# Rework of the start-up phase: RMS-norm chains split for the first rows, row-by-row transposes for both halves, and a moved key copy

A Trainium2 kernel in raw Bass, reviewed for correctness before it was run.

## The reference

~~~python
import math
import jax, jax.numpy as jnp
from jax import lax
import numpy as np
D_MODEL = 1024
BATCH = 1
SEQ = 1024
DEPTH = 1
HEAD_DIM = 64
N_HEADS_A = 8
N_HEADS_B = 4
N_HEADS_MEM = 4
W_A = N_HEADS_A * HEAD_DIM
W_B = N_HEADS_B * HEAD_DIM
W_M = N_HEADS_MEM * HEAD_DIM
MIX_WIDTH = W_A + W_B + W_M
DILATED_PATTERNS = ((128, 1), (512, 4), (2048, 16))
N_IDX_HEADS = 8
IDX_DIM = 64
TOPK_MAX = 256
N_MEM = 256
Q_BLOCK = 128
RMS_EPS = 1e-6
SPLIT_SIZES = (W_A, W_A, W_A, W_B, HEAD_DIM, HEAD_DIM, W_M, MIX_WIDTH,
               N_IDX_HEADS * IDX_DIM, IDX_DIM, N_IDX_HEADS)
IN_COLS = W_A * 3 + W_B + 2 * HEAD_DIM + W_M + MIX_WIDTH + N_IDX_HEADS * IDX_DIM + IDX_DIM + N_IDX_HEADS
kernel_name = "hybrid_dilated_dsa_memory_block"
def rms_norm(x, g):
    x32 = x.astype(jnp.float32)
    y = x32 * lax.rsqrt(jnp.mean(x32 * x32, axis=-1, keepdims=True) + RMS_EPS)
    return (y * g.astype(jnp.float32)).astype(x.dtype)
def alibi_slopes(n):
    return 2.0 ** (-8.0 * jnp.arange(1, n + 1, dtype=jnp.float32) / n)
def dilated_band_attention(q, k, v, slopes, window, dilation):
    B, T, H, Dh = q.shape
    band = window // dilation
    n = T // dilation
    nb = -(-n // band)
    n_pad = nb * band
    def to_sub(a):
        a = a.reshape(B, n, dilation, H, Dh).transpose(0, 2, 3, 1, 4)
        a = jnp.pad(a, ((0, 0), (0, 0), (0, 0), (0, n_pad - n), (0, 0)))
        return a.reshape(B, dilation, H, nb, band, Dh)
    def with_prev(a):
        prev = jnp.pad(a, ((0, 0), (0, 0), (0, 0), (1, 0), (0, 0), (0, 0)))[:, :, :, :-1]
        return jnp.concatenate([prev, a], axis=4)
    qs = to_sub(q)
    kb = with_prev(to_sub(k))
    vb = with_prev(to_sub(v))
    s = jnp.einsum('brhnqc,brhnkc->brhnqk', qs, kb).astype(jnp.float32) * (Dh ** -0.5)
    qi = jnp.arange(band)[:, None]
    ki = jnp.arange(2 * band)[None, :]
    dist = band + qi - ki
    blk = jnp.arange(nb)[:, None, None]
    valid = (dist >= 0) & (dist <= band) & (blk * band + ki - band >= 0)
    bias = -slopes[:, None, None, None] * (dist * dilation).astype(jnp.float32)[None, None]
    s = jnp.where(valid, s + bias, -jnp.inf)
    m = jnp.max(s, axis=-1, keepdims=True)
    p = jnp.exp(s - m)
    l = jnp.sum(p, axis=-1, keepdims=True)
    o = jnp.einsum('brhnqk,brhnkc->brhnqc', p.astype(vb.dtype), vb).astype(jnp.float32) / l
    lse = (m + jnp.log(l))[..., 0]
    o = o.reshape(B, dilation, H, n_pad, Dh)[:, :, :, :n].transpose(0, 3, 1, 2, 4).reshape(B, T, H, Dh)
    lse = lse.reshape(B, dilation, H, n_pad)[..., :n].transpose(0, 3, 1, 2).reshape(B, T, H)
    return o, lse
def dilated_mixture_attention(q, k, v, slopes):
    outs, lses = [], []
    for window, dilation in DILATED_PATTERNS:
        o, lse = dilated_band_attention(q, k, v, slopes, window, dilation)
        outs.append(o)
        lses.append(lse)
    wts = jax.nn.softmax(jnp.stack(lses, axis=0), axis=0)
    return jnp.sum(wts[..., None] * jnp.stack(outs, axis=0), axis=0)
def dsa_attention(qB, kB, vB, qI, kI, wI, slopes):
    B, T, H, Dh = qB.shape
    k_sel = min(TOPK_MAX, T // 4)
    nblk = T // Q_BLOCK
    pos = jnp.arange(T)
    def blocks(a):
        return a.reshape(B, nblk, Q_BLOCK, *a.shape[2:]).swapaxes(0, 1)
    def one_block(args):
        qb, qib, wib, tq = args
        logits = jnp.einsum('bqhc,bsc->bqhs', qib, kI).astype(jnp.float32) * (IDX_DIM ** -0.5)
        score = jnp.einsum('bqh,bqhs->bqs', wib.astype(jnp.float32) * (N_IDX_HEADS ** -0.5),
                           jax.nn.relu(logits))
        causal = pos[None, :] <= tq[:, None]
        score = jnp.where(causal, score, -jnp.inf)
        _, idx = lax.top_k(score, k_sel)
        gather = jax.vmap(lambda kv, ii: kv[ii])
        k_g = gather(kB, idx)
        v_g = gather(vB, idx)
        s = jnp.einsum('bqhc,bqkc->bhqk', qb, k_g).astype(jnp.float32) * (Dh ** -0.5)
        dist = (tq[:, None] - idx).astype(jnp.float32)
        s = s - slopes[None, :, None, None] * dist[:, None]
        admissible = (idx <= tq[:, None])[:, None]
        s = jnp.where(admissible, s, -jnp.inf)
        p = jax.nn.softmax(s, axis=-1)
        return jnp.einsum('bhqk,bqkc->bqhc', p.astype(v_g.dtype), v_g)
    out = lax.map(one_block, (blocks(qB), blocks(qI), blocks(wI), pos.reshape(nblk, Q_BLOCK)))
    return out.swapaxes(0, 1).reshape(B, T, H, Dh)
def memory_attention(q, k, v):
    s = jnp.einsum('bthc,bmhc->bhtm', q, k).astype(jnp.float32) * (q.shape[-1] ** -0.5)
    p = jax.nn.softmax(s, axis=-1)
    return jnp.einsum('bhtm,bmhc->bthc', p.astype(v.dtype), v)
def setup_inputs(seed: int = 0) -> dict:
    key = jax.random.key(seed)
    ks = jax.random.split(key, 8)
    f32 = jnp.float32
    x = jax.random.normal(ks[0], (BATCH, SEQ, D_MODEL), f32)
    mem = jax.random.normal(ks[1], (BATCH, N_MEM, D_MODEL), f32)
    g_in = 1.0 + 0.01 * jax.random.normal(ks[2], (DEPTH, D_MODEL), f32)
    g_mem = 1.0 + 0.01 * jax.random.normal(ks[3], (DEPTH, D_MODEL), f32)
    w_in = jax.random.normal(ks[4], (DEPTH, D_MODEL, IN_COLS), f32) * (D_MODEL ** -0.5)
    w_mem_kv = jax.random.normal(ks[5], (DEPTH, D_MODEL, 2 * W_M), f32) * (D_MODEL ** -0.5)
    w_out = jax.random.normal(ks[6], (DEPTH, MIX_WIDTH, D_MODEL), f32) * (MIX_WIDTH ** -0.5)
    g_final = 1.0 + 0.01 * jax.random.normal(ks[7], (D_MODEL,), f32)
    return {"x": x, "mem": mem, "g_in": g_in, "g_mem": g_mem, "w_in": w_in,
            "w_mem_kv": w_mem_kv, "w_out": w_out, "g_final": g_final}
def reference(x, mem, g_in, g_mem, w_in, w_mem_kv, w_out, g_final):
    B, T, _ = x.shape
    split_points = np.cumsum(np.array(SPLIT_SIZES))[:-1].tolist()
    slopes_a = alibi_slopes(N_HEADS_A)
    slopes_b = alibi_slopes(N_HEADS_B)
    for layer in range(DEPTH):
        h = rms_norm(x, g_in[layer])
        proj = h @ w_in[layer]
        qA, kA, vA, qB, kB, vB, qM, gate, qI, kI, wI = jnp.split(proj, split_points, axis=-1)
        qA = qA.reshape(B, T, N_HEADS_A, HEAD_DIM)
        kA = kA.reshape(B, T, N_HEADS_A, HEAD_DIM)
        vA = vA.reshape(B, T, N_HEADS_A, HEAD_DIM)
        qB = qB.reshape(B, T, N_HEADS_B, HEAD_DIM)
        qM = qM.reshape(B, T, N_HEADS_MEM, HEAD_DIM)
        qI = qI.reshape(B, T, N_IDX_HEADS, IDX_DIM)
        mem_n = rms_norm(mem, g_mem[layer])
        kvM = mem_n @ w_mem_kv[layer]
        kM, vM = jnp.split(kvM, 2, axis=-1)
        kM = kM.reshape(B, -1, N_HEADS_MEM, HEAD_DIM)
        vM = vM.reshape(B, -1, N_HEADS_MEM, HEAD_DIM)
        oA = dilated_mixture_attention(qA, kA, vA, slopes_a)
        oB = dsa_attention(qB, kB, vB, qI, kI, wI, slopes_b)
        oM = memory_attention(qM, kM, vM)
        o = jnp.concatenate([oA.astype(x.dtype).reshape(B, T, W_A),
                             oB.astype(x.dtype).reshape(B, T, W_B),
                             oM.astype(x.dtype).reshape(B, T, W_M)], axis=-1)
        o = o * jax.nn.silu(gate)
        x = x + o @ w_out[layer]
    return rms_norm(x, g_final)
_drawn_inputs = setup_inputs
def setup_inputs(seed=0):
    import zlib
    import numpy as np
    out = dict(_drawn_inputs(seed))
    spreads = {}
    factors = {'g_in': 4.214, 'g_mem': 8.0, 'g_final': 5.722}
    for name, (base, spread) in spreads.items():
        noise = np.random.default_rng([zlib.crc32(name.encode()), seed]).standard_normal(out[name].shape)
        drawn = base * np.exp(spread * noise) if base else spread * noise
        out[name] = __import__('jax').numpy.asarray(drawn.astype(out[name].dtype))
    for name, factor in factors.items():
        out[name] = (out[name] * factor).astype(out[name].dtype)
    return out
~~~

## The kernel before

This version passed the check below.

Parts that the change does not touch are left out, as marked.

~~~python
import math
from contextlib import ExitStack
import numpy as np
import concourse.bass as bass
from concourse import mybir
F32 = mybir.dt.float32
F32R = mybir.dt.float32r
ALU = mybir.AluOpType
ACT = mybir.ActivationFunctionType
AX_X = mybir.AxisListType.X
P = 128
T = 1024
D = 1024
KD = D // P
NT = T // P
N_MEM = 256
MT = N_MEM // P
DH = 64
HALF = 512
H_A, H_B, H_M, H_I = 8, 4, 4, 8
TOPK = 256
FIRST_TOPK = TOPK // P
EPS = 1e-6
BIG = 1e30
C_QA, C_KA, C_VA = 0, 512, 1024
C_QB = 1536
C_KB = C_QB + H_B * DH
C_VB = C_KB + DH
C_QM = C_VB + DH
C_GATE = C_QM + H_M * DH
C_QI = C_GATE + 1024
C_KI = C_QI + H_I * DH
C_WI = C_KI + DH
PAIRS = [("M", 0, 6), ("A", 0, 0), ("A", 1, 1), ("A", 2, 2), ("A", 3, 3), ("B", 0, 4), ("B", 1, 5), ("M", 1, 7)]
NP = len(PAIRS)
STEPS = NP * NT
GATES_WITH = {NP - 3: [NP - 3, NP - 1], NP - 1: []}
# ... lines 38 to 56 left out
W_TILES = w_tiles()
W_OF = {(what, p): n for n, (what, p, _) in enumerate(W_TILES)}
N_W = len(W_TILES)
PRE_W = W_OF["q", 0] + 1
SLOT = {"k": 0, "kvB": 0, "gate": 2, "v": 4, "q": 6}
Q_SLOT = [0] * (NP - 1) + [2]
# ... lines 63 to 66 left out
ENDING = {0: (("gate", NP - 2), 0), 1: (("q", NP - 1), 0), 3: (("gate", NP - 2), 1), 5: (("q", NP - 1), 1)}
LAST_GATE_AT = [(NP - 3, 4), (NP - 3, 5)]
# ... lines 69 to 79 left out
LAST_A = NP - 4
LAST_A_QUERIES = [5, 7]
OPENED = {(LAST_A, 4), (LAST_A, 6), (NP - 2, 4)}
# ... lines 83 to 102 left out
WO_AT = {STEPS - NT - 6: [0], STEPS - NT - 4: [1, 2], STEPS - NT - 3: [3], STEPS - NT - 2: [4, 5], STEPS - NT - 1: [6, 7]}
WO_ROOM = [0, 1, 2, 3, 4, 0, 1, 2]
MIXED_ROOM = [3, 2]
OUT_TILES = [4, 5, 6, 7, 0, 1, 2, 3]
OUT_UNITS = [(t, b) for t in OUT_TILES for b in range(2)]
LATE = [4, 5, 6, 7]
FILL_OUT = {STEPS - 8: (None, None, (4, 0)), STEPS: (None, None, (3, 1))}
for _n in range(7):
    FILL_OUT[STEPS - 7 + _n] = (OUT_UNITS[2 * _n + 1], None, OUT_UNITS[2 * _n + 2])
LENT_OUT = [u for u in OUT_UNITS if u[1] == 0]
EARLY_ROWS = [0, 1, 2]
SHARED_ROWS = [3, 4]
LAST_ROWS = [5, 6, 7]
MIX_AT = {STEPS - NT - 1: [0], STEPS - NT: [1], STEPS - 7: [2], STEPS - 6: [3],
          STEPS - 5: [4], STEPS - 4: [5], STEPS - 3: [6], STEPS - 2: [7]}
PART_AT = {STEPS - NT - 3: (NP - 2, 0), STEPS - NT: (NP - 2, 1), STEPS - 4: (NP - 1, 0), STEPS: (NP - 1, 1)}
PARTS = list(PART_AT.values())
PART_SLOT = {NP - 2: 6, NP - 1: 4}
# ... lines 121 to 135 left out
V_TURNS = [v_turn_of_step(s) for s in range(STEPS) if v_turn_of_step(s)]
def v_turns_before(p, b):
    return V_TURNS.index((p, b))
IDX_TILES = list(range(FIRST_TOPK, NT))
PAIRS_I = H_I // 2
IDX_UNITS = [(i, 2 * j + a) for j in range(PAIRS_I) for a in range(2) for i in IDX_TILES]
PER_PAIR = 2 * len(IDX_TILES)
HELD_UNITS = 2
X_OFF = {i: sum(P * (q + 1) for q in range(FIRST_TOPK, i)) for i in IDX_TILES}
X_COLS = sum(P * (q + 1) for q in IDX_TILES)
K_SLOT = [2, 4]
ROUNDS = TOPK // 8
HALVINGS = 12
NEVER = -3e38
PORTIONS = HALVINGS + 5
CHOICE_SPANS = [5, 5, 5, 6, 6, 7]
# ... lines 152 to 165 left out
CHOICE_AT, SETTLED_AT = choice_plan()
def idx_schedule(uses):
    out = []
    for j in range(PAIRS_I):
# ... lines 170 to 182 left out
def build_program(nc, x, mem, g_in, g_mem, w_in, w_mem, w_out, g_final, dist_tab, a_tab, out):
    with ExitStack() as ctx:
        def sb(name, shape, dt=F32):
            return ctx.enter_context(nc.sbuf_tensor(name, shape, dt))
        def sem(name):
            return ctx.enter_context(nc.semaphore(name))
# ... lines 189 to 203 left out
        mixed_dram = nc.dram_tensor("mixed_scratch", (NP - 2, P, T), F32, kind="Internal").ap()
# ... lines 205 to 244 left out
        s_ps = [ctx.enter_context(nc.psum_tensor(f"s_ps{a}", [P, T], F32)) for a in range(2)]
        pt_both = ctx.enter_context(nc.psum_tensor("pt_ps", [P, 2, 4, P], F32))
        pt_ps = [pt_both[:, a, :, :] for a in range(2)]
        idx_ps = [s_ps[0][:, :], s_ps[1][:, :], pt_both[:, :, :, :].rearrange("p a b c -> p (a b c)")]
        o_ps = ctx.enter_context(nc.psum_tensor("o_ps", [P, HALF], F32))
        j_ps = ctx.enter_context(nc.psum_tensor("j_ps", [P, HALF], F32))
# ... lines 251 to 372 left out
        def wait_evacuated(eng, m):
            eng.wait_ge(j_free, m + 1)
            if splits(m + 1):
                eng.wait_ge(j_split, splits(m + 1))
# ... lines 377 to 382 left out
        def _(sp):
# ... lines 384 to 393 left out
            def load_rows(r):
                sp.dma_start(x_raw[r], x_t[r] if r < NT else mem_t[r - NT]).then_inc(x_in[r], 16)
            def load_wm(w):
                if w >= 2:
# ... lines 398 to 409 left out
            load_wm(1)
            sp.wait_ge(turned, 2 * KD)
            sp.dma_start(dist[:, :], dist_tab).then_inc(consts_in, 16)
            for w in range(3, PRE_W + 1):
# ... lines 414 to 422 left out
            def store_mixed(p, g):
                cut = slice(HALF * g, HALF * g + HALF)
                sp.wait_ge(og_ready, 2 * p + g + 1)
                sp.dma_start(mixed_dram[p][:, cut], gates(p)[:, cut]).then_inc(og_stored[g], 16)
            def wait_wo_used(n):
                for q in rooms_before(n):
# ... lines 429 to 506 left out
        def _(pool):
            pool.memset(ident[:, :], 0.0).then_inc(ident_ready, 1)
            pool.wait_ge(ident_ready, 1)
            pool.affine_select(out=ident[:, :], in_=ident[:, :], compare_op=ALU.not_equal, fill=1.0, base=0,
# ... lines 511 to 530 left out
            def part_lo(s):
# ... lines 532 to 534 left out
                pool.tensor_tensor(qk[:, PART_SLOT[p] + 1, tokens], gates(p)[:, tokens],
                                   qk[:, PART_SLOT[p], tokens].bitcast(F32), ALU.subtract).then_inc(part_lo_ready, 1)
            pool.wait_ge(x_ready, NT // 2 - 1)
            for w in range(PRE_W + 1):
                split_lo(w)
# ... lines 540 to 544 left out
            for s in range(STEPS):
                p, i = pair_of_step(s)
                if s in SETTLED_AT:
# ... lines 548 to 554 left out
                    pool.tensor_scalar(x_slice(t), picked[:, n - 1::-1], -2e38, BIG,
                                       ALU.is_le, ALU.mult).then_inc(half_mask, 1)
                    masks += 1
                    pool.wait_ge(half_mask, masks)
# ... lines 559 to 573 left out
            for t in SHARED_ROWS:
                pool.wait_ge(ysq_ready, t + 1)
                pool.tensor_tensor(y_rows[t], y_rows[t], gf_row, ALU.mult).then_inc(y_gained, 1)
        @block.scalar
        def _(act):
            junk = prob[:, 0, 0, :]
            squares = [0]
            def square_sum(r):
                act.wait_ge(x_in[r], 16)
                if squares[0]:
                    act.wait_ge(squares_ready, squares[0])
                squares[0] += 1
                act.activation(junk, x_raw[r], ACT.Square, accum_out=stat[:, 0, r:r + 1]).then_inc(squares_ready, 1)
            roots = [0]
            def root(a, b):
                act.wait_ge(var_ready, roots[0] + 1)
                roots[0] += 1
                act.activation(stat[:, 2, a:b], stat[:, 1, a:b], ACT.Sqrt).then_inc(root_ready, 1)
            def split_hi(w):
                if w == 1:
                    act.wait_ge(w_second_in, 16)
                else:
                    act.wait_ge(w_in_sem, 16 * sum(len(W_TILES[q][2]) for q in range(w + 1) if q != 1))
                if w >= 2:
                    act.wait_ge(j_done, projected(w - 2))
                n = width(w)
                act.activation(w_hl[:, w % 2, 0, :, 0:n], raw_of(w)[:, :, 0:n], ACT.Copy).then_inc(w_hi_ready, 1)
            def evacuate(m):
                kind, w, b = uses[m]
                bank = bank_of(m)
                act.wait_ge(j_done, m + 1)
                cut = slice(HALF * b, HALF * b + HALF)
                if kind == "mem":
                    dst = km[:, w, 0, :] if w < 2 else vmT[:, w - 2, :]
                    last = act.activation(dst, bank[:, 0:N_MEM], ACT.Copy)
                elif kind == "memturn":
                    last = act.activation(v_m[:, :, :], bank[:, :].rearrange("p (t f) -> p t f", t=MT), ACT.Copy)
                elif kind == "wturn":
                    last = act.activation(w_i[:, :, :], bank[:, 0:NT * H_I].rearrange("p (t c) -> p t c", t=NT),
                                          ACT.Copy, scale=float(H_I) ** -0.5)
                else:
                    what, p, _ = W_TILES[w]
                    if what in ("v", "kvB") and b == 1:
                        act.wait_ge(v_turned, v_turns_before(p, 1))
                    if what in ("kIwI", "kvB"):
                        act.activation(kk_b[0:DH, 0, cut], bank[0:DH, :], ACT.Copy)
                        n = H_I if what == "kIwI" else DH
                        dst = w_iT[b] if what == "kIwI" else vT[0:n, :]
                        last = act.activation(dst, bank[DH:DH + n, :], ACT.Copy)
                    elif what == "qI":
                        at = first_token(m)
                        cut = slice(HALF * b + at, HALF * b + HALF)
                        act.activation(q_i[0:DH, 2 * p, cut], bank[0:DH, at:], ACT.Copy, scale=DH ** -0.5)
                        last = act.activation(q_i[DH:P, 2 * p + 1, cut], bank[DH:P, at:], ACT.Copy, scale=DH ** -0.5)
                    elif what == "k":
                        last = act.activation(qk[:, K_SLOT[p % 2], cut], bank[:, :], ACT.Copy)
                    elif what == "v":
                        last = act.activation(vT[:, :], bank[:, :], ACT.Copy)
                    elif what == "q" and PAIRS[p][0] != "B":
                        last = act.activation(qk[:, Q_SLOT[p], cut], bank[:, :], ACT.Copy, scale=query_scale(p, 0))
                    elif what == "q":
                        for a in range(2):
                            rows = slice(DH * a, DH * a + DH)
                            last = act.activation(qk[rows, Q_SLOT[p], cut], bank[rows, :], ACT.Copy,
                                                  scale=query_scale(p, a))
                    else:
                        if p == NP - 1:
                            act.wait_ge(pv_done, CHUNK0[(NP - 3) * NT])
                        elif p >= 1:
                            act.wait_ge(og_stored[b], 16 * p)
                        last = act.activation(gates(p)[:, cut], bank[:, :], ACT.Copy)
                last.then_inc(j_free, 1)
                if m in key_uses:
                    act.wait_ge(j_free, m + 1)
                    act.activation(kk_b[DH:P, 0, cut], kk_b[0:DH, 0, cut].bitcast(F32), ACT.Copy).then_inc(k_copied, 1)
                if kind == "w" and W_TILES[w][0] == "gate" and b == 1:
                    act.wait_ge(j_free, m + 1)
                    act.activation(gates(W_TILES[w][1]), gates(W_TILES[w][1]), ACT.Silu).then_inc(gate_ready, 1)
            def high(v):
                half, k = v // KD, v % KD
                act.wait_ge(turned, v + 1)
                act.activation(h_hi[:, k, HALF * half:HALF * half + HALF], turn_banks[v % 6], ACT.Copy,
                               scale=g_cols[:, k:k + 1]).then_inc(hi_ready, 1)
            def keep_mem(k):
                act.wait_ge(mem_turned, k // 2 + 1)
                cut = slice(N_MEM * (k % 2), N_MEM * (k % 2) + N_MEM)
                act.activation(memT[:, k, :], turn_banks[k // 2][:, cut], ACT.Copy,
                               scale=g_cols[:, KD + k:KD + k + 1]).then_inc(mem_ready, 1)
            act.wait_ge(eight_ready, 1 + HALVINGS + 1)
            act.activation(stat[:, 2, 0:1], rungs[:, 0, 0:1], ACT.Sqrt).then_inc(root_ready, 1)
            def scale_row(r, chain):
                act.wait_ge(x_inverse, chain)
                act.activation(x_raw[r], x_raw[r], ACT.Copy, scale=stat[:, 3, r:r + 1]).then_inc(x_scaled, 1)
            square_sum(0)
            square_sum(2)
            square_sum(3)
            root(0, 4)
            split_hi(0)
            scale_row(3, 1)
            split_hi(1)
            act.wait_ge(g_ready, 1)
            for v in range(KD):
                high(v)
            square_sum(4)
            square_sum(6)
            root(4, 8)
            evacuate(0)
            scale_row(7, 2)
            for v in range(KD, 2 * KD):
                high(v)
            evacuate(1)
            square_sum(NT)
            square_sum(NT + 1)
            root(NT, NT + MT)
            evacuate(2)
            split_hi(2)
            evacuate(3)
            for k in range(KD):
                keep_mem(k)
            split_hi(3)
            evacuate(4)
            for what, n, k in idx_schedule(uses):
                if what == "unit":
                    i, _ = IDX_UNITS[n]
                    act.wait_ge(idx_scored, n + 1)
                    if n >= 4:
# ... lines 700 to 702 left out
                elif k == KD - 1:
                    evacuate(n)
                    if uses[n][0] == "w" and uses[n][2] == 1:
                        split_hi(uses[n][1] + 2)
            m = use_number["w", W_OF["q", 0], 0]
            evacuate(m)
# ... lines 709 to 713 left out
            def mix_hi(n):
                act.wait_ge(mixed_in[n % 2], 16 * (n // 2 + 1))
                if n >= 2:
                    act.wait_ge(out_done, 2 * (n - 1))
                act.activation(w_hl[:, n % 2, 0, 0:NP - 2, :], mixed[n % 2], ACT.Copy).then_inc(mix_hi_ready, 1)
            def part_hi(s):
                p, g = PART_AT[s]
                tokens = slice(HALF * g, HALF * g + HALF)
                act.wait_ge(og_ready, 2 * p + g + 1)
                act.activation(qk[:, PART_SLOT[p], tokens], gates(p)[:, tokens], ACT.Copy).then_inc(part_hi_ready, 1)
            def square_row(t):
                if t in LATE:
# ... lines 726 to 728 left out
                if t >= 1:
                    act.wait_ge(ysq_ready, t)
                act.activation(sq_junk, y_rows[t], ACT.Square, accum_out=stat[:, 0, t:t + 1]).then_inc(ysq_ready, 1)
            def y_root(n, a, b):
                act.wait_ge(yvar_ready, n + 1)
                act.activation(stat[:, 2, a:b], stat[:, 1, a:b], ACT.Sqrt).then_inc(yroot_ready, 1)
            next_w = PRE_W + 2
            def copy_probT(s, c):
# ... lines 737 to 740 left out
                n = len(chunks(s)[c])
                act.activation(probT[:, g % 2, 0, 0:n, :], pt_ps[0][:, 0:n, :], ACT.Copy).then_inc(pt_ready[0], 1)
            def keep_values(p, b):
                act.wait_ge(v_turned, v_turns_before(p, b) + 1)
                n = P if PAIRS[p][0] == "A" else DH
                dst = v_sb[:, p % 2, 4 * b:4 * b + 4, :] if n == P else v_b[:, 4 * b:4 * b + 4, :]
                act.activation(dst, pt_ps[0][:, :, 0:n], ACT.Copy).then_inc(v_kept, 1)
            def exponent(s, a):
                p, i = pair_of_step(s)
# ... lines 750 to 754 left out
            for s in range(STEPS + 1):
# ... lines 756 to 766 left out
                if s < STEPS:
# ... lines 768 to 775 left out
                    for n in wo_of_step(s):
                        act.wait_ge(wo_in[WO_ROOM[n]], 16 * (len(rooms_before(n)) + 1))
                        act.wait_ge(j_done, use_number["w", N_W - 1, n // 4] + 1)
                        act.activation(wo_chunk(wo_hi, n), wo_raw[WO_ROOM[n]].rearrange("p (b c) -> p b c", b=2),
                                       ACT.Copy).then_inc(wo_hi_ready, 1)
                if s in MIX_AT and s <= STEPS - NT:
                    act.wait_ge(j_done, projected(N_W - 1))
# ... lines 783 to 788 left out
                if s == STEPS - 1:
                    for t in EARLY_ROWS:
                        square_row(t)
            assert m == len(uses)
            for t in range(len(EARLY_ROWS), NT):
                square_row(t)
            y_root(1, len(EARLY_ROWS), NT)
            act.wait_ge(y_inverse, 1)
            for n, t in enumerate(SHARED_ROWS):
                act.wait_ge(y_gained, n + 1)
                act.activation(y_rows[t], y_rows[t], ACT.Copy, scale=stat[:, 3, t:t + 1]).then_inc(y_scaled, 1)
        @block.vector
        def _(dve):
# ... lines 802 to 806 left out
            def variance(a, b, ready):
                dve.tensor_scalar(stat[:, 1, a:b], stat[:, 0, a:b], 1.0 / D, EPS, ALU.mult, ALU.add).then_inc(ready, 1)
            def inverse_root(a, b):
                v, r, y, t = (stat[:, n, a:b] for n in range(1, 5))
                link(dve.reciprocal(y, r))
                link(dve.scalar_tensor_tensor(out=t, in0=y, scalar=-0.5, in1=y, op0=ALU.mult, op1=ALU.mult))
                link(dve.scalar_tensor_tensor(out=t, in0=t, scalar=1.0, in1=v, op0=ALU.mult, op1=ALU.mult))
                link(dve.scalar_tensor_tensor(out=y, in0=t, scalar=1.5, in1=y, op0=ALU.add, op1=ALU.mult))
            def low(v):
                half, k = v // KD, v % KD
                dve.wait_ge(hi_ready, v + 1)
                at = (slice(None), k, slice(HALF * half, HALF * half + HALF))
                dve.scalar_tensor_tensor(out=h_lo[at], in0=turn_banks[v % 6], scalar=g_cols[:, k:k + 1],
                                         in1=h_hi[at].bitcast(F32), op0=ALU.mult,
                                         op1=ALU.subtract).then_inc(lo_ready, 1)
            junk = prob[:, 0, 1, 0:HALF]
            def square_sum(r):
                dve.wait_ge(x_in[r], 16)
                partial = stat[:, 4, r:r + 1]
                link(dve.tensor_tensor_reduce(junk, x_raw[r][:, 0:HALF], x_raw[r][:, 0:HALF], 1.0, 0.0,
                                              ALU.mult, ALU.add, partial))
                link(dve.tensor_tensor_reduce(junk, x_raw[r][:, HALF:D], x_raw[r][:, HALF:D], 1.0, 0.0,
                                              ALU.mult, ALU.add, stat[:, 0, r:r + 1]))
                link(dve.scalar_tensor_tensor(out=stat[:, 0, r:r + 1], in0=stat[:, 0, r:r + 1], scalar=1.0, in1=partial,
                                              op0=ALU.mult, op1=ALU.add))
            chains = [0]
            def scale_rows(a, b, squared):
                dve.wait_ge(squares_ready, squared)
                variance(a, b, var_ready)
                chains[0] += 1
                dve.wait_ge(root_ready, chains[0] + 1)
                inverse_root(a, b)
                dve.drain().then_inc(x_inverse, 1)
                for r in range(a, b if a >= NT else b - 1):
                    dve.tensor_scalar(x_raw[r], x_raw[r], stat[:, 3, r:r + 1], None, ALU.mult).then_inc(x_ready, 1)
            dve.wait_ge(g_turned, 1)
            dve.tensor_copy(g_cols[:, :], o_ps[:, 0:2 * KD]).then_inc(g_ready, 1)
            square_sum(1)
            dve.wait_ge(g_ready, 1)
            scale_rows(0, 4, 3)
            for v in range(KD):
                low(v)
            square_sum(5)
            square_sum(7)
            scale_rows(4, 8, 5)
            def split_low(m):
                kind, w, b = uses[m]
                bank = bank_of(m)
                if kind == "mem":
                    dve.wait_ge(j_free, m + 1)
                    dve.scalar_tensor_tensor(out=km[:, w, 1, :], in0=bank[:, 0:N_MEM], scalar=1.0,
                                             in1=km[:, w, 0, :].bitcast(F32), op0=ALU.mult,
                                             op1=ALU.subtract).then_inc(j_split, 1)
                    return
                what, p, _ = W_TILES[w]
                at = first_token(m)
                cut = slice(HALF * b + at, HALF * b + HALF)
                dve.wait_ge(j_free, m + 1)
                def part(dst, rows, hi, scale=1.0):
                    return dve.scalar_tensor_tensor(out=dst, in0=bank[rows, at:], scalar=scale, in1=hi.bitcast(F32),
                                                    op0=ALU.mult, op1=ALU.subtract)
                lower, upper, both = slice(0, DH), slice(DH, P), slice(0, P)
                if what in ("kIwI", "kvB"):
                    part(kk_b[lower, 1, cut], lower, kk_b[lower, 0, cut])
                    last = part(kk_b[upper, 1, cut], lower, kk_b[lower, 0, cut])
                elif what == "k":
                    slot = K_SLOT[p % 2]
                    last = part(qk[both, slot + 1, cut], both, qk[both, slot, cut])
                elif what == "qI":
                    part(q_i[upper, 2 * p, cut], lower, q_i[lower, 2 * p, cut], DH ** -0.5)
                    last = part(q_i[lower, 2 * p + 1, cut], upper, q_i[upper, 2 * p + 1, cut], DH ** -0.5)
                elif PAIRS[p][0] != "B":
                    hi, lo = qk[:, Q_SLOT[p], cut], qk[:, Q_SLOT[p] + 1, cut]
                    last = part(lo, both, hi, query_scale(p, 0))
                else:
                    hi, lo = qk[:, Q_SLOT[p], cut], qk[:, Q_SLOT[p] + 1, cut]
                    part(lo[lower, :], lower, hi[lower, :], query_scale(p, 0))
                    last = part(lo[upper, :], upper, hi[upper, :], query_scale(p, 1))
                last.then_inc(j_split, 1)
            split_low(0)
            for v in range(KD, 2 * KD):
                low(v)
            split_low(1)
            scale_rows(NT, NT + MT, 7)
            split_low(2)
            split_low(3)
            def largest(i):
                dve.tensor_reduce(reach[:, i - FIRST_TOPK:i - FIRST_TOPK + 1], x_slice(i), AX_X, ALU.max,
                                  apply_absolute_value=True).then_inc(reach_ready, 1)
            dve.wait_ge(j_free, use_number[("wturn", 0, 0)] + 1)
            for what, u, k in idx_schedule(uses):
                if what == "fill":
                    if k == KD - 1 and is_split(u):
                        split_low(u)
                    continue
                i, h = IDX_UNITS[u]
                dve.wait_ge(relu_ready, u + 1)
                n = P * (i + 1)
                wt = w_i[:, i, h:h + 1]
                if h == 0:
                    dve.tensor_scalar(x_slice(i), relu[u % 4][:, 0:n], wt, None, ALU.mult).then_inc(idx_added, 1)
                else:
                    dve.wait_ge(idx_added, u - len(IDX_TILES) + 1)
                    dve.scalar_tensor_tensor(out=x_slice(i), in0=relu[u % 4][:, 0:n], scalar=wt, in1=x_slice(i),
                                             op0=ALU.mult, op1=ALU.add).then_inc(idx_added, 1)
            for b in range(2):
                split_low(use_number["w", W_OF["q", 0], b])
            dve.wait_ge(idx_added, len(IDX_UNITS))
            largest(IDX_TILES[0])
            def choose(t, slot):
# ... lines 917 to 919 left out
                if slot == 0:
# ... lines 921 to 924 left out
                    link(dve.tensor_scalar(rungs[:, 1, :], rungs[:, 0, :], reach[:, t - FIRST_TOPK:t - FIRST_TOPK + 1],
                                           None, ALU.mult))
                    link(dve.memset(level, 0.0))
                elif slot <= HALVINGS:
                    link(dve.tensor_scalar(some, xs, level, None, ALU.is_ge, ALU.add, accum_out=count))
                    link(dve.scalar_tensor_tensor(out=step, in0=count, scalar=float(TOPK),
                                                  in1=rungs[:, 1, slot - 1:slot], op0=ALU.is_ge, op1=ALU.mult))
                    link(dve.scalar_tensor_tensor(out=level, in0=level, scalar=rungs[:, 1, slot:slot + 1], in1=step,
                                                  op0=ALU.subtract, op1=ALU.add))
                elif slot == HALVINGS + 1:
                    link(dve.scalar_tensor_tensor(out=level, in0=rungs[:, 1, HALVINGS:], scalar=-1.01, in1=level,
                                                  op0=ALU.mult, op1=ALU.add))
                    link(dve.tensor_scalar(some, xs[:, ::-1], level, None, ALU.is_lt, ALU.add, accum_out=count))
                    link(dve.tensor_scalar(extra, count, -1.0, float(n - TOPK), ALU.mult, ALU.add))
# ... lines 939 to 1003 left out
            def invert_sums(p, g):
# ... lines 1005 to 1007 left out
                link(dve.reciprocal(inverse, inverse))
                dve.tensor_copy(linv[:, :, :, :], inverse.unsqueeze(3).broadcast_to([P, 4, 2, DH])).then_inc(linv_ready, 1)
                groups[0] += 1
            def finish_group(p, g):
# ... lines 1012 to 1014 left out
                dve.tensor_tensor(gates(p)[:, cut], pt_ps[0][:, :, :].rearrange("p a b -> p (a b)"),
                                  gates(p)[:, cut], ALU.mult).then_inc(linv_used, 1)
                dve.wait_ge(linv_used, groups[0])
                dve.wait_ge(pv_done, CHUNK0[p * NT + 4 * g + 4])
                dve.tensor_tensor(gates(p)[:, cut], o_ps[:, :], gates(p)[:, cut], ALU.mult).then_inc(og_ready, 1)
            def add_out(t, b):
                row = y_rows[t][:, HALF * b:HALF * b + HALF]
# ... lines 1022 to 1034 left out
            def final_norm(t):
                dve.scalar_tensor_tensor(out=y_rows[t], in0=y_rows[t], scalar=stat[:, 3, t:t + 1], in1=gf_row,
                                         op0=ALU.mult, op1=ALU.mult).then_inc(y_final, 1)
            for s in range(STEPS + 1):
                p, i = pair_of_step(s)
# ... lines 1040 to 1083 left out
        def _(pe):
            pe.wait_ge(ident_ready, 2)
            def turn(v):
                half, k = v // KD, v % KD
                pe.wait_ge(x_ready, (NT // 2 - 1) * (half + 1))
                pe.wait_ge(x_scaled, half + 1)
                if v >= 6:
                    pe.wait_ge(lo_ready, v - 5)
                for c in range(4):
                    last = pe.transpose(turn_banks[v % 6][:, P * c:P * c + P], x_raw[4 * half + c][:, P * k:P * k + P],
                                        ident[:, :])
                last.then_inc(turned, 1)
            def turn_mem(n):
                if n == 0:
                    pe.wait_ge(x_ready, NT - 2 + MT)
                    pe.wait_ge(lo_ready, 2 * KD)
                for a in range(2):
                    for t in range(MT):
                        at = N_MEM * a + P * t
                        k = 2 * n + a
                        last = pe.transpose(turn_banks[n][:, at:at + P], x_raw[NT + t][:, P * k:P * k + P], ident[:, :])
                last.then_inc(mem_turned, 1)
            def fill(m, ks=range(KD)):
                kind, w, b = uses[m]
                bank = bank_of(m)
                if free_before(m) > 0 and ks[0] == 0:
# ... lines 1110 to 1117 left out
                elif kind == "memturn":
                    pe.wait_ge(j_free, use_number["mem", 3, 0] + 1)
                    for t in range(MT):
                        for f in range(2):
                            at = N_MEM * t + P * f
                            last = pe.transpose(bank[:, at:at + P], vmT[:, f, P * t:P * t + P], ident[:, :])
                elif kind == "wturn":
                    pe.wait_ge(j_free, use_number["w", 0, 1] + 1)
                    for t in range(NT):
                        last = pe.transpose(bank[:, H_I * t:H_I * t + H_I],
                                            w_iT[t // 4][:, P * (t % 4):P * (t % 4) + P], ident[0:H_I, 0:H_I])
                else:
                    if ks[0] == 0:
                        pe.wait_ge(w_lo_ready, w + 1)
                    n = width(w)
                    hi, lo = w_hl[:, w % 2, 0], w_hl[:, w % 2, 1]
                    passes = [(hi, h_hi), (hi, h_lo), (lo, h_hi)]
                    at = first_token(m)
                    for k in ks:
                        if m < 4:
                            pe.wait_ge(lo_ready, KD * b + k + 1)
                        for q, (a, c) in enumerate(passes):
                            last = pe.matmul(bank[0:n, at:], a[:, k, 0:n], c[:, k, HALF * b + at:HALF * b + HALF],
                                             start=(k == 0 and q == 0), stop=(k == KD - 1 and q == 2))
                if kind not in ("w", "mem") or ks[-1] == KD - 1:
                    last.then_inc(j_done, 1)
            def stay_busy(turns):
                for n in range(turns):
                    pe.transpose(j_ps[:, P * (n % 4):P * (n % 4) + P], ident[:, :], ident[:, :])
            pe.wait_ge(rows_in, 32)
            pe.transpose(o_ps[:, 0:2 * KD], g_rows[:, :], ident[0:2 * KD, 0:2 * KD]).then_inc(g_turned, 1)
            pe.wait_ge(squares_ready, 1)
            stay_busy(8)
            pe.wait_ge(squares_ready, 2)
            stay_busy(8)
            pe.wait_ge(var_ready, 1)
            stay_busy(10)
            for n, r in enumerate([0, 3, 1, 2]):
                if r == 3:
                    pe.wait_ge(x_scaled, 1)
                else:
                    pe.wait_ge(x_ready, r + 1)
                for v in range(6):
                    last = pe.transpose(turn_banks[v][:, P * r:P * r + P], x_raw[r][:, P * v:P * v + P], ident[:, :])
                    if n == 3:
                        last.then_inc(turned, 1)
            pe.wait_ge(g_ready, 1)
            fill(0, range(0, 2))
            turn(6)
            turn(7)
            fill(0, range(2, KD))
            fill(1)
            for v in range(KD, KD + 6):
                turn(v)
            fill(2, range(0, 2))
            turn(KD + 6)
            turn(KD + 7)
            fill(2, range(2, KD))
            fill(3)
            for n in range(KD // 2):
                turn_mem(n)
            fill(4)
            def product(banks, q, keys_hi, keys_lo, i, n):
                q_hi, q_lo = qk[:, q, :], qk[:, q + 1, :]
                tile = slice(P * i, P * i + P)
                last = [None, None]
                for c in range(0, n, HALF):
                    keys = slice(c, min(c + HALF, n))
                    for m, (q, k) in enumerate([(q_hi, keys_hi), (q_lo, keys_hi), (q_hi, keys_lo)]):
                        for a in range(2):
                            rows = slice(DH * a, DH * a + DH)
                            last[a] = pe.matmul(banks[a][:, keys], q[rows, tile], k[rows, keys],
                                                start=(m == 0), stop=(m == 2))
                return last
            def score_unit(u):
                i, h = IDX_UNITS[u]
                if h % 2 == 0 and i == FIRST_TOPK:
                    wait_evacuated(pe, use_number["w", W_OF["qI", h // 2], 1])
                    if u == 0:
                        pe.wait_ge(k_copied, 2)
                        pe.wait_ge(mem_ready, KD)
                if u == 2:
                    wait_evacuated(pe, use_number["wturn", 0, 0])
                if u >= 3:
                    pe.wait_ge(relu_ready, u - 2)
                tile = slice(P * i, P * i + P)
                for c in range(0, P * (i + 1), HALF):
                    keys = slice(c, min(c + HALF, P * (i + 1)))
                    for n in range(2):
                        last = pe.matmul(idx_ps[u % 3][:, keys], q_i[:, h, tile], kk_i[:, n, keys],
                                         start=(n == 0), stop=(n == 1))
                last.then_inc(idx_scored, 1)
            for what, n, k in idx_schedule(uses):
                if what == "fill":
                    fill(n, range(k, k + 1))
# ... lines 1213 to 1219 left out
            def scores(s):
                p, i = pair_of_step(s)
                g = PAIRS[p][0]
                if i % 4 == 0:
                    wait_evacuated(pe, use_number["w", W_OF["q", p], i // 4])
                    if ("kvB", p) in W_OF:
                        pe.wait_ge(k_copied, key_uses.index(use_number["w", W_OF["kvB", p], i // 4]) + 1)
                if s >= 1 and key_tiles(s) > 4 >= key_tiles(s - 1):
                    lent = [m for m, b in enumerate(bank_ids) if b == 3 and steps_of_uses[m - n_pre] < s]
# ... lines 1229 to 1281 left out
            def turn_values(s):
                p, b = v_turn_of_step(s)
                pe.wait_ge(j_free, use_number["w", *projection_of_step(s - 1)] + 1)
                pe.wait_ge(pt_ready[0], CHUNK0[s])
                if s // 4 >= 1:
# ... lines 1287 to 1302 left out
            def project_out(t, b):
# ... lines 1304 to 1312 left out
                else:
                    wait_evacuated(pe, len(uses) - 1)
                if b == 0:
                    pe.wait_ge(mix_lo_ready, n + 1)
# ... lines 1317 to 1389 left out
_INS = ["x", "mem", "g_in", "g_mem", "w_in", "w_mem_kv", "w_out", "g_final"]
def kernel(**inputs):
# ... lines 1392 to 1398 left out
    for name in _INS + list(tables):
        a = _np.ascontiguousarray(tables[name] if name in tables else inputs[name])
        arrays[f"in_{name}_dram"] = a
        args.append(nc.dram_tensor(f"in_{name}_dram", a.shape, _mybir.dt.from_np(a.dtype), kind="ExternalInput").ap())
    args.append(nc.dram_tensor("out_0_dram", (1, T, D), F32, kind="ExternalOutput").ap())
# ... lines 1404 to 1407 left out
~~~

## The change

The change shortens the start of the kernel, where the token rows are normalised and turned before the first projections. Rows 0 to 2 get their own inverse-root chain, so scaling and transposing can begin before row 3's squares are summed. The square sum of row 5 moves from the Vector engine to the Scalar engine. Both halves are now turned row by row through one helper, `turn_rows`, so the tensor engine starts on each row once it is scaled, and the first key copy is issued after row 7's scaling.

~~~diff
--- before.py
+++ after.py
@@ -597,8 +597,13 @@
                 if w >= 2:
                     act.wait_ge(j_done, projected(w - 2))
                 n = width(w)
                 act.activation(w_hl[:, w % 2, 0, :, 0:n], raw_of(w)[:, :, 0:n], ACT.Copy).then_inc(w_hi_ready, 1)
+            def copy_keys(m):
+                b = uses[m][2]
+                cut = slice(HALF * b, HALF * b + HALF)
+                act.wait_ge(j_free, m + 1)
+                act.activation(kk_b[DH:P, 0, cut], kk_b[0:DH, 0, cut].bitcast(F32), ACT.Copy).then_inc(k_copied, 1)
             def evacuate(m):
                 kind, w, b = uses[m]
                 bank = bank_of(m)
                 act.wait_ge(j_done, m + 1)
@@ -642,11 +647,10 @@
                         elif p >= 1:
                             act.wait_ge(og_stored[b], 16 * p)
                         last = act.activation(gates(p)[:, cut], bank[:, :], ACT.Copy)
                 last.then_inc(j_free, 1)
-                if m in key_uses:
-                    act.wait_ge(j_free, m + 1)
-                    act.activation(kk_b[DH:P, 0, cut], kk_b[0:DH, 0, cut].bitcast(F32), ACT.Copy).then_inc(k_copied, 1)
+                if m in key_uses and m > 0:
+                    copy_keys(m)
                 if kind == "w" and W_TILES[w][0] == "gate" and b == 1:
                     act.wait_ge(j_free, m + 1)
                     act.activation(gates(W_TILES[w][1]), gates(W_TILES[w][1]), ACT.Silu).then_inc(gate_ready, 1)
             def high(v):
@@ -665,21 +669,24 @@
                 act.wait_ge(x_inverse, chain)
                 act.activation(x_raw[r], x_raw[r], ACT.Copy, scale=stat[:, 3, r:r + 1]).then_inc(x_scaled, 1)
             square_sum(0)
             square_sum(2)
+            root(0, 3)
             square_sum(3)
-            root(0, 4)
             split_hi(0)
-            scale_row(3, 1)
+            root(3, 4)
+            scale_row(2, 1)
             split_hi(1)
             act.wait_ge(g_ready, 1)
             for v in range(KD):
                 high(v)
             square_sum(4)
+            square_sum(5)
             square_sum(6)
             root(4, 8)
             evacuate(0)
-            scale_row(7, 2)
+            scale_row(7, 3)
+            copy_keys(0)
             for v in range(KD, 2 * KD):
                 high(v)
             evacuate(1)
             square_sum(NT)
@@ -829,27 +836,38 @@
                                               ALU.mult, ALU.add, stat[:, 0, r:r + 1]))
                 link(dve.scalar_tensor_tensor(out=stat[:, 0, r:r + 1], in0=stat[:, 0, r:r + 1], scalar=1.0, in1=partial,
                                               op0=ALU.mult, op1=ALU.add))
             chains = [0]
-            def scale_rows(a, b, squared):
+            def begin_chain(a, b, squared):
                 dve.wait_ge(squares_ready, squared)
                 variance(a, b, var_ready)
+            def end_chain(a, b):
                 chains[0] += 1
                 dve.wait_ge(root_ready, chains[0] + 1)
                 inverse_root(a, b)
                 dve.drain().then_inc(x_inverse, 1)
+            def scale_row(r):
+                dve.tensor_scalar(x_raw[r], x_raw[r], stat[:, 3, r:r + 1], None, ALU.mult).then_inc(x_ready, 1)
+            def scale_rows(a, b, squared):
+                begin_chain(a, b, squared)
+                end_chain(a, b)
                 for r in range(a, b if a >= NT else b - 1):
-                    dve.tensor_scalar(x_raw[r], x_raw[r], stat[:, 3, r:r + 1], None, ALU.mult).then_inc(x_ready, 1)
+                    scale_row(r)
             dve.wait_ge(g_turned, 1)
             dve.tensor_copy(g_cols[:, :], o_ps[:, 0:2 * KD]).then_inc(g_ready, 1)
             square_sum(1)
             dve.wait_ge(g_ready, 1)
-            scale_rows(0, 4, 3)
+            begin_chain(0, 3, 2)
+            end_chain(0, 3)
+            scale_row(0)
+            begin_chain(3, 4, 3)
+            scale_row(1)
+            end_chain(3, 4)
+            scale_row(3)
             for v in range(KD):
                 low(v)
-            square_sum(5)
             square_sum(7)
-            scale_rows(4, 8, 5)
+            scale_rows(4, 8, 6)
             def split_low(m):
                 kind, w, b = uses[m]
                 bank = bank_of(m)
                 if kind == "mem":
@@ -886,9 +904,9 @@
             split_low(0)
             for v in range(KD, 2 * KD):
                 low(v)
             split_low(1)
-            scale_rows(NT, NT + MT, 7)
+            scale_rows(NT, NT + MT, 8)
             split_low(2)
             split_low(3)
             def largest(i):
                 dve.tensor_reduce(reach[:, i - FIRST_TOPK:i - FIRST_TOPK + 1], x_slice(i), AX_X, ALU.max,
@@ -1145,31 +1163,34 @@
                 for n in range(turns):
                     pe.transpose(j_ps[:, P * (n % 4):P * (n % 4) + P], ident[:, :], ident[:, :])
             pe.wait_ge(rows_in, 32)
             pe.transpose(o_ps[:, 0:2 * KD], g_rows[:, :], ident[0:2 * KD, 0:2 * KD]).then_inc(g_turned, 1)
+            def turn_rows(half, rows):
+                on_dve = 3 * half
+                for n, r in enumerate(rows):
+                    if r in (2, 7):
+                        pe.wait_ge(x_scaled, half + 1)
+                    else:
+                        on_dve += 1
+                        pe.wait_ge(x_ready, on_dve)
+                    c = P * (r % 4)
+                    for v in range(6):
+                        last = pe.transpose(turn_banks[v][:, c:c + P], x_raw[r][:, P * v:P * v + P], ident[:, :])
+                        if n == 3:
+                            last.then_inc(turned, 1)
             pe.wait_ge(squares_ready, 1)
-            stay_busy(8)
+            stay_busy(10)
             pe.wait_ge(squares_ready, 2)
-            stay_busy(8)
-            pe.wait_ge(var_ready, 1)
             stay_busy(10)
-            for n, r in enumerate([0, 3, 1, 2]):
-                if r == 3:
-                    pe.wait_ge(x_scaled, 1)
-                else:
-                    pe.wait_ge(x_ready, r + 1)
-                for v in range(6):
-                    last = pe.transpose(turn_banks[v][:, P * r:P * r + P], x_raw[r][:, P * v:P * v + P], ident[:, :])
-                    if n == 3:
-                        last.then_inc(turned, 1)
+            turn_rows(0, [0, 1, 2, 3])
             pe.wait_ge(g_ready, 1)
             fill(0, range(0, 2))
             turn(6)
             turn(7)
             fill(0, range(2, KD))
             fill(1)
-            for v in range(KD, KD + 6):
-                turn(v)
+            pe.wait_ge(lo_ready, KD)
+            turn_rows(1, [4, 5, 7, 6])
             fill(2, range(0, 2))
             turn(KD + 6)
             turn(KD + 7)
             fill(2, range(2, KD))
~~~

## The check

The check is the build for the chip, then a run in the instruction-level simulator with its race detector on. The run must end, and the outputs must be finite and agree with the reference within bounds. The ways it can end:

A. it passes
B. a data race: two accesses to the same memory (SBUF, PSUM or DRAM) that nothing orders, a PSUM bank conflict among them
C. a semaphore race: a wait that different increments can meet, or an increment or clear that is not ordered with a wait and can change what the wait sees
D. deadlock or hang: instructions wait on each other for ever, whether the build finds the cycle, the simulator stops, or the run times out
E. NaN or inf turns up in an output or on the way
F. wrong values: finite, but they differ from the reference by more than the check allows
G. a read of memory that was never written or still holds another tile's data, or an access out of bounds
H. the build refuses the kernel: no space, an operand or instruction that the hardware rules do not allow, or a check of the builder such as low-precision accumulation
I. the chip stops the program with an error

## The review, before the run

**Square sums.** ACT sums rows 0, 2, 3, then 4, 5, 6, then the two memory rows, so `squares_ready` reaches 3, 6 and 8. The DVE waits are 2 (rows 0 and 2; row 1 is its own linked sum), 3, 6 and 8. Each in-place scaling therefore follows the read of that row. Safe.

**Chains.**
- `root_ready` is 1 from the warm-up, then 2, 3, 4, 5. `end_chain` waits for `chains[0] + 1` = 2, 3, 4, 5.
- `var_ready` is waited at 1 to 4, with one increment per chain.
- `x_inverse` is 1 for `scale_row(2, 1)` and 3 for `scale_row(7, 3)`. Both are right.
- The `stat` columns 0:3 and 3:4 are disjoint.

**Deadlock.** ACT runs `root(0,3)`, `split_hi(0)`, `root(3,4)`. DVE issues the second variance after `scale_row(0)`, which needs only the first root. No cycle shows, unless an omitted load of weight 0 waits on the rows.

**`x_ready` and `x_scaled`.** DVE scales 0, 1, 3, then 4, 5, 6, then the memory rows, giving 3, 6 and 8. PE waits 1, 2, `x_scaled` 1, 3 in the first half and 4, 5, `x_scaled` 2, 6 in the second. Pool's wait for 3 and `turn_mem`'s wait for 8 still hold.

**`copy_keys(0)`.** It follows `evacuate(0)` on ACT and waits for `j_free` 1. It precedes every later key copy, so the order of `k_copied` is unchanged. `split_low(0)` only reads the lower rows of plane 0 and writes plane 1. Safe.

**Reuse of the turn banks.** `pe.wait_ge(lo_ready, KD)` makes all eight first-half blocks consumed before the second half overwrites any bank. Safe.

**Which bank holds which block: least trust.** The consumers are unchanged. `high(v)` waits `turned >= v + 1` and reads `turn_banks[v % 6]` as block `k = v % KD`; `low(v)` reads the same bank. With `KD = 8`:
- v = 8: bank 2, k = 0
- v = 9: bank 3, k = 1
- v = 10: bank 4, k = 2
- v = 11: bank 5, k = 3
- v = 12: bank 0, k = 4
- v = 13: bank 1, k = 5

The removed `turn(v)` loop used exactly this mapping. The new helper writes `turn_banks[v][:, c:c + P]` from `x_raw[r][:, P * v:P * v + P]` with `v` in 0..5 for either half. For half 0 this agrees with the consumers. For half 1, bank b holds block b, while the readers expect the rotation by 8 % 6 = 2.

The order breaks as well as the data. In half 1 the last row is 6, and its six transposes raise `turned` to 9 at bank 0, 10 at bank 1 and 11 at bank 2. ACT's `high(8)` wakes at 9 and reads all 512 columns of bank 2. PE has yet to write columns 256:384 of that bank and signals that write only at 11. Nothing orders the two.

`high(9)` wakes at 10 and reads bank 3, which is signalled at 12. It may escape in time, because ACT is slower than the short transposes, but `high(8)` does not. By then ACT should have finished `scale_row(7, 3)` and `copy_keys(0)` and be parked on the wait, since `fill(1)` and row 7's transposes come first on PE. The read starts while PE is between banks 1 and 2. The Trainium skill's PSUM page says TensorE writing a bank and quadrant while ScalarE reads it is a collision, not a stall.

If the race were not reported, `h_hi[:, 0, 512:]` would hold block 2 scaled by block 0's gains, and likewise for k = 1 to 5. Tokens 512 to 1023 would be projected from permuted features, giving finite but plainly wrong output. Bank 2 still holds first-half data, so no NaN arises. The race comes earlier in the run than the output comparison.

**Shapes and build.** `turn_rows` slices 128-wide columns of six existing banks. No new operand form appears.

Chances: A 2%, B 85%, C 2%, D 2%, E 0.5%, F 7%, G 1%, H 0.5%, I 0%.

Forecast: B

## The result

The version failed with a data race.

~~~text
PsumBankConflict: PSUM bank conflict (core 0): Activation READ(s_ps1) and the earlier PE WRITE(s_ps1) both use PSUM bank 2, partitions 0-31, and nothing orders them: the earlier instruction is PE instruction #122 and engine Activation is only synchronized with PE instructions through #120. Two engines may not access one 2048-byte PSUM bank within the same 32-partition quadrant at the same time, reads included and whether or not their bytes overlap (here partitions 0-127 on PE and 0-127 on Activation): the bank is one single-ported RAM per partition and the hardware does not arbitrate. On trn2 the NEFF runs to completion and NRT reports TRAINIUM_NC_ERROR_TYPE_PSUM_COLLISION (NRT_EXEC_COMPLETED_WITH_ERR, code 1004), a colliding read can return corrupted data and a colliding Activation or DVE write is mostly dropped; measured for every pairing of a PE write, an Activation read or write and a DVE read or write in one block, clean across quadrants and across banks. Order the two with a semaphore wait, or put them on different banks. (neuron-cc's scheduler fences such pairs, in a pass concourse does not run; Tile serializes the accesses to each PSUM bank.)
Prior Instruction I-3810 :  PE Matmult out=[dt.float32@s_ps1_set+256:[[1024, 128], [1, 128]]] in=[dt.float32@ident_set:[[128, 128], [1, 128]], dt.float32@bias_set+256:[[2048, 128], [1, 128]]] start_tensor_calc=True stop_tensor_calc=True is_transpose=True tile_size=(128, 128) tile_position=(0, 0)  update:S[turned]++1
Current Instruction I-524 : ACT Activation wait:S[turned]>=9 out=[dt.float32r@h_hi_set+512:[[8192, 128], [1, 512]]] in=[dt.float32@s_ps1_set:[[1024, 128], [1, 512]], 0, dt.float32@g_cols_set:[[16, 128], [1, 1]], 0] func=ActivationFunctionType.Copy  update:S[hi_ready]++1
~~~

## The repair

A later version passed the same check. Against the failing version:

~~~diff
--- before.py
+++ after.py
@@ -1168,19 +1168,20 @@
                 on_dve = 3 * half
                 for n, r in enumerate(rows):
                     if r in (2, 7):
                         pe.wait_ge(x_scaled, half + 1)
                     else:
                         on_dve += 1
                         pe.wait_ge(x_ready, on_dve)
                     c = P * (r % 4)
                     for v in range(6):
-                        last = pe.transpose(turn_banks[v][:, c:c + P], x_raw[r][:, P * v:P * v + P], ident[:, :])
+                        bank = turn_banks[(KD * half + v) % 6]
+                        last = pe.transpose(bank[:, c:c + P], x_raw[r][:, P * v:P * v + P], ident[:, :])
                         if n == 3:
                             last.then_inc(turned, 1)
             pe.wait_ge(squares_ready, 1)
             stay_busy(10)
             pe.wait_ge(squares_ready, 2)
             stay_busy(10)
             turn_rows(0, [0, 1, 2, 3])
             pe.wait_ge(g_ready, 1)
             fill(0, range(0, 2))
~~~

## Why

**The fault.** `turn_rows` chooses the PSUM bank by `turn_banks[v]`, with `v` running from 0 to 5, for both halves. The readers choose it by block number. `high(v)` and `low(v)` read `turn_banks[v % 6]`, and in the second half their `v` runs from `KD` = 8. They look for block k = 0 in bank 8 % 6 = 2, then k = 1 to 5 in banks 3, 4, 5, 0, 1. The removed loop `for v in range(KD, KD + 6): turn(v)` used that mapping. In the first half the two mappings agree, so the first use of the helper is sound.

**Order of events.** In the second half rows 4, 5, 7 are turned first. Row 6 is last, and only then does `if n == 3:` raise `turned`. It stands at 8 after the first half (six from `turn_rows`, two from `turn(6)` and `turn(7)`). Row 6 raises it to 9 after bank 0, to 10 after bank 1 and to 11 after bank 2. `high(8)` waits for `turned >= 9` and reads all 512 columns of bank 2, so it knows of bank 0's transpose but not of bank 2's.

**The message fits this.** Counting PE instructions from 1:

- 1 transpose of the gains and 20 of `stay_busy`
- 24 for the first half's rows
- 24 matmuls in each of `fill(0)` and `fill(1)`
- 8 for `turn(6)` and `turn(7)`
- 18 for rows 4, 5 and 7

That is 119. Instruction #120 is row 6 into bank 0, and #122 is row 6 into bank 2. The write at `s_ps1_set+256` is column P * (6 % 4) = 256. The reader writes `h_hi_set+512`, which is block 0 of the second half, and waits for `S[turned]>=9`. The tool says it is synchronised through #120 only.

By the same count `high(9)`, `high(10)` and `high(11)` read banks 3, 4 and 5 at 10, 11 and 12, while those banks are signalled at 12, 13 and 14. `high(12)` and `high(13)` read banks 0 and 1 after they are signalled, but find the wrong block there.

**The repair.** Two lines matter: `bank = turn_banks[(KD * half + v) % 6]` and the transpose that now writes `bank`. Half 0 is unchanged. Half 1 writes banks 2, 3, 4, 5, 0, 1, so the increment to 9 belongs to bank 2, to 10 to bank 3, and so on. Each reader's wait now covers the last write of the bank it reads, and the bank holds the block it expects. This cures both the order and the data. The later version passed the same check.

No wait was added or moved. `pe.wait_ge(lo_ready, KD)` only protects the first half's banks from being overwritten early, and it stands as before. The split chains, the moved square sum and `copy_keys` are untouched by the repair, so they did not cause the failure.

**Not settled.** The run stopped at the first conflict. That the pairs of `high(9)`, `high(10)` and `high(11)` would also be reported, or that the output would be wrong if only the order were fixed, is inferred from the code and is not run.

## On a chip

Yes. The Trainium skill's PSUM page says that a TensorE write and a ScalarE read in one bank and quadrant at the same time raise a collision error and that the read mostly returns wrong data; whether the two overlap on a given run depends on timing. By the code alone, the second half would also be given the wrong blocks with no overlap at all, so the output would be wrong in any case (not run).

## The review in hindsight

The review forecast B, and the deciding step was to put the unchanged readers beside the new writer: "For half 1, bank b holds block b, while the readers expect the rotation by 8 % 6 = 2." It then set the increments against the waits (9, 10, 11 against `high(8)` at 9) and named the bank, the columns 256:384 and the waiting instruction that the tool reported.

One flaw is real. After "Nothing orders the two", the review argued from timing. It said "The read starts while PE is between banks 1 and 2", and that `high(9)` "may escape in time". The tool calls the PE write the earlier instruction and objects that ACT is synchronised only through #120. The missing order was enough, and guesses about speed were not needed. By the same count `high(9)` is just as unordered, and so are `high(10)` and `high(11)`, which the review did not list.

## What to carry to other kernels

When a loop is folded into a helper that serves two phases, compare the helper's buffer index with the readers' index in each phase separately. A rotation such as `v % 6` over 8 blocks agrees in the first phase and is shifted by 2 in the second. Then check that the increment which meets a reader's wait comes from the last write of the very bank that reader uses, from a later matmul, transpose or drain on PE, or from an instruction whose engine had already waited for one of these, as `hi_ready` does for `low(v)`. A count that adds up does not by itself prove the order if the increments belong to other banks.
